# A change to a kernel

A Trainium2 kernel in raw Bass. Each change is traced through the code before it is run; then its result is given, and at the end why.

## The inputs

From the reference program:

~~~python
D_MODEL = 2048
BATCH = 1
SEQ = 256
DEPTH = 2
DEC_BATCH = 8
DEC_SEQ = 4
PAST_LEN = 2048
PAGE_SIZE = 128
EXPAND = 2
D_INNER = EXPAND * D_MODEL
N_AB = (DEPTH + 1) // 2
N_C = DEPTH // 2
CHUNK = 64
EPS = 1e-6
GLA_WIDTH = D_INNER // 2
GLA_HEADS = 4
GLA_DK = GLA_WIDTH // 2 // GLA_HEADS
GLA_DV = GLA_WIDTH // GLA_HEADS
GLA_QK = GLA_HEADS * GLA_DK
GLA_LOWRANK = 16
GLA_GATE_TEMP = 16.0
ML_WIDTH = D_INNER // 2
ML_HEADS = 4
ML_DK = ML_WIDTH // 2 // ML_HEADS
ML_DV = ML_WIDTH // ML_HEADS
ML_QK = ML_HEADS * ML_DK
ML_CONV = 4
AB_SPLITS = (GLA_QK, GLA_QK, GLA_WIDTH, GLA_WIDTH, GLA_LOWRANK,
             ML_QK, ML_QK, ML_WIDTH, ML_WIDTH, ML_WIDTH, ML_HEADS, ML_HEADS)
AB_IN = 2 * GLA_QK + 2 * GLA_WIDTH + GLA_LOWRANK + 2 * ML_QK + 3 * ML_WIDTH + 2 * ML_HEADS
SSD_HEAD_DIM = 64
SSD_HEADS = D_INNER // SSD_HEAD_DIM
SSD_GROUPS = 8
SSD_HPG = SSD_HEADS // SSD_GROUPS
SSD_STATE = 128
SSD_CONV = 4
SSD_CONV_DIM = D_INNER + 2 * SSD_GROUPS * SSD_STATE
~~~

The reference program's inputs, by name, type and shape:

~~~text
x_prompt: float32 [1, 256, 2048]
x_sample: float32 [8, 4, 2048]
state_gla: float32 [1, 8, 4, 256, 512]
state_mlstm_c: float32 [1, 8, 4, 256, 512]
state_mlstm_n: float32 [1, 8, 4, 256]
state_mlstm_m: float32 [1, 8, 4]
state_mlstm_conv: float32 [1, 8, 3, 2048]
state_ssm: float32 [1, 8, 64, 64, 128]
state_ssm_conv: float32 [1, 8, 3, 6144]
norm_ab: float32 [1, 2048]
w_in_ab: float32 [1, 2048, 14360]
gla_w_a2: float32 [1, 16, 1024]
gla_b_a: float32 [1, 1024]
gla_norm: float32 [1, 2048]
mlstm_conv_w: float32 [1, 4, 2048]
mlstm_conv_b: float32 [1, 2048]
mlstm_b_i: float32 [1, 4]
mlstm_b_f: float32 [1, 4]
mlstm_norm: float32 [1, 2048]
w_out_ab: float32 [1, 4096, 2048]
norm_c: float32 [1, 2048]
w_in_c: float32 [1, 2048, 10304]
ssd_conv_w: float32 [1, 4, 6144]
ssd_conv_b: float32 [1, 6144]
ssd_dt_bias: float32 [1, 64]
ssd_a_log: float32 [1, 64]
ssd_d: float32 [1, 64]
ssd_norm: float32 [1, 4096]
w_out_c: float32 [1, 4096, 2048]
final_norm: float32 [2048]
~~~

## The kernel

This version passes the check below. Parts that the changes do not touch are left out, as marked.

~~~python
from contextlib import ExitStack
import concourse.bass as bass
import numpy as np
from concourse import mybir
from concourse.alu_op_type import AluOpType as ALU
F32 = mybir.dt.float32
F32R = mybir.dt.float32r
U32 = mybir.dt.uint32
ACT = mybir.ActivationFunctionType
P = 128
D = 2048
TP, NB, TD = 256, 8, 4
TS = NB * TD
PAIR = 2 * TD
T = TP + TS
S0 = TP
KT = D // P
HD = 4
DK, DV = 256, 512
GW = 256
UK = 4
UNITS = 4
# ... lines 23 to 25 left out
SSD_H, SSD_P, SSD_N, SSD_G = 64, 64, 128, 8
# ... lines 27 to 34 left out
        self.eng, self.sem, self.n = eng, sem, 0
# ... lines 36 to 57 left out
        self.fold = sb("fold", [P, TS])
# ... lines 59 to 68 left out
def load_unit(sp, core, ws, quad, j, src):
    sp.wait_ge(ws["split"], quad * UNITS + (j + 1))
    sp.sem_inc(ws["turns"], 1)
    sp.dma_start(core.w_raw[:, j % RAW], src).then_inc(ws["arrived"][j % RAW], 16)
# ... lines 73 to 109 left out
class NormJob:
    def __init__(self, core, sem, tag, xT, wcol, sq, var, r, tmp, y=None):
        self.core, self.xT, self.wcol, self.y = core, xT, wcol, y
        self.sq, self.var, self.r, self.tmp = sq, var, r, tmp
        self.ready, self.squared, self.scaled, self.high, self.var_ok, self.r0, self.done, self.sq_free, self.total = (
            sem(f"{tag}_{n}") for n in "x_ready squared scaled high variance r_first normed sq_free total".split())
        self.root = sem(f"{tag}_root")
        self.stored = [sem(f"{tag}_x_stored{q}") for q in range(KT // 4)]
    def store(self, sp, dst, q):
        sp.wait_ge(self.ready, 4 * q + 4)
        sp.dma_start(dst[:, 4 * q:4 * q + 4], self.xT[:, 4 * q:4 * q + 4]).then_inc(self.stored[q], 16)
# ... lines 121 to 197 left out
def setup(nc, core, io, scr, ws, gw):
    with ExitStack() as tmp:
        sb = lambda n, s, d=F32: core.sb(n, s, d, tmp)
        sem = lambda n: nc.alloc_semaphore(name="su_" + n)
# ... lines 202 to 214 left out
        rows = lambda ap: ap.rearrange("o (t c) -> (o t) c", c=P)
# ... lines 216 to 223 left out
        def _(sp):
# ... lines 225 to 235 left out
        def _(pool):
# ... lines 237 to 272 left out
            for src, slot, row in plan[6:]:
                pool.dma_start(par[row:row + src.shape[0], slot], src).then_inc(p_in_pool, 16)
            wv = io["w_in_ab"][0].rearrange("(k p) c -> p k c", p=P)
            for c, src, n in ((0, 6144, 16), (32, 14352, 4), (64, 14356, 4)):
                pool.dma_start(gw[0][:, :, c:c + n], wv[:, :, src:src + n]).then_inc(gw_in, 16)
        @block.vector
        def _(dve):
# ... lines 280 to 291 left out
            def masks_and_parameters():
# ... lines 293 to 305 left out
                st.then_wait(dve.tensor_copy(core.fold[:], core.ident[:, 0:TS]))
                for q in range(1, 4):
                    st.then_wait(dve.tensor_tensor(core.fold[:], core.fold[:], core.ident[:, TS * q:TS * q + TS], ALU.add))
# ... lines 309 to 320 left out
        def _(act):
            st = Steps(act, act_s)
            for src, slot, row in plan[:6]:
                act.dma_start(par[row:row + src.shape[0], slot], src).then_inc(p_in, 16)
# ... lines 325 to 332 left out
        def _(pe):
# ... lines 334 to 361 left out
        self.core, self.io, self.out, self.scr, self.g = core, io, out, scr, g
# ... lines 363 to 409 left out
        core, B = self.core, self.core.bank
# ... lines 411 to 432 left out
        core, g, B = self.core, self.g, self.core.bank
# ... lines 434 to 489 left out
UPD = 16
def ab_mixers(nc, core, io, out, scr, g, ws):
    with ExitStack() as tmp:
        sb = lambda n, s, d=F32: core.sb(n, s, d, tmp)
        sem = lambda n: nc.alloc_semaphore(name="ab_" + n)
# ... lines 495 to 500 left out
        state = sb("state", [P, NB, 2, DV])
# ... lines 502 to 508 left out
        v3, k3m = sb("v3", [P, DV], F32R), sb("k3m", [P, 2, DK], F32R)
# ... lines 510 to 519 left out
        dec = sb("decay", [P, 2, NB])
        wn, cw, ncur, acur = sb("norm_w", [P, 4]), sb("conv_w", [P, 4, 5]), sb("n_cur", [P, 2, NB]), sb("a_cur", [P, 3])
        tail = sb("conv_tail", [P, 4, 27])
        names = ("gb_in gb_used proj_free gates_taken qk_used e0 e_exp e_exps e_tanh ml_conv ml_rows_in ml_rows_used tail_rows tail_turned "
                 "tail_copied tail_out att att_done v_turned v_rows k_turned k_rows k_rest den den_read o_psum o_out o_sq rms var_ok r_first "
                 "pstate pstate_out pstate_stored n_psum n_done n_stored upd upd_done o_ready o_stored tanh_o arg dexp states state_rows q_wide "
                 "tanh_z sq_sum dve act pool_w").split()
        s = {n: sem(n) for n in names}
        st_in = [sem(f"state_in{b}") for b in range(NB)]
        st_out = [sem(f"state_out{b}") for b in range(NB)]
        tmp.close()
        with ExitStack() as over:
            g0 = Gates0(core, sem, io, out, scr, g, over, ahead, gap)
        op = OutProj(core, sem, io, scr, ws, False, 0)
        *bufs, _ = rest_buffers(core, "oa", tmp, False, skip)
        gw = sb("out_dt_w", [P, KT, 64])
        cqf = cq[:].rearrange("p m c -> p (m c)")
        op.place([cqf[:, c:c + 2 * T].rearrange("p (m t) -> p m t", t=T) for c in (0, 2 * T)] + [Ek[:], kf[:]], *bufs[:2])
        rest = OutRest(nc, core, sem, io, out, scr, op, gw, *bufs[2:], None)
        block = tmp.enter_context(nc.Block())
        B = core.bank
# ... lines 541 to 547 stand in the diff
            return 6160 + (h * DK, 1024 + h * DK, 2048 + h * DV, 2048 + GW + h * DV, 4096 + h * DV, 4096 + GW + h * DV,
                           6144 + h * DV, 6144 + GW + h * DV)[gr]
        def turns(eng, written_out=False):
            yield (0, 0, 0, None, None, None)
# ... lines 552 to 565 left out
        def load_head(sp, ml, h, q0, first=0):
            for gr in range(first, 8 if ml else 6):
                c0 = source(ml, h, gr)
                for j in range(UNITS):
                    load_unit(sp, core, ws, q0 + gr, j, wv[:, UK * j:UK * j + UK, bass.ds(c0, GW)])
        @block.sync
        def _(sp):
# ... lines 573 to 602 left out
            rest.sync(sp)
        def pool_wait(pool, sm, value):
            pool.wait_ge(sm, value)
            pool.sem_inc(s["pool_w"], 1)
# ... lines 607 to 617 stand in the diff
            pool.dma_start(gb, scr["gcum"][:, bass.ds(h * 2, 2), :]).then_inc(s["gb_in"], 16)
        def load_rows(pool, h):
            if isinstance(h, int) and h == 0:
                pool_wait(pool, s["gb_used"], 4)
            else:
                pool_wait(pool, s["ml_rows_used"], h)
            pool.dma_start(mlb[:], scr["ml_rows"][bass.ds(h, 1), :].partition_broadcast(P)).then_inc(s["ml_rows_in"], 16)
        def scan_dmas(pool, ml, h, H, next_state, next_rows=None):
            if ml:
                pool_wait(pool, s["tail_copied"], h + 1)
                for k, c0 in ((0, 0), (1, 1024)):
                    pool.dma_start(out["mcv_p"][0, 0][:, bass.ds(h * DK + c0, DK)], tailr[0:3, k * DK:(k + 1) * DK]
                                   ).then_inc(s["tail_out"], 16)
                    pool.dma_start(out["mcv_s"][0].rearrange("b t c -> (b t) c")[:, bass.ds(h * DK + c0, DK)],
                                   tailr[3:27, k * DK:(k + 1) * DK]).then_inc(s["tail_out"], 16)
            dst = out["mc_p" if ml else "gla_p"][0, 0]
            pool_wait(pool, s["pstate_out"], H + 1)
            pool.dma_start(dst[bass.ds(h, 1)].rearrange("o (k p) v -> p (o k) v", p=P), pst[:]).then_inc(s["pstate_stored"], 16)
            if ml:
                pool_wait(pool, s["n_done"], h + 1)
                pool.dma_start(out["mn_p"][0, 0][bass.ds(h, 1)], npr).then_inc(s["n_stored"], 16)
                pool.dma_start(out["mn_s"][0].rearrange("b h k -> b (h k)")[:, bass.ds(h * DK, DK)], nout
                               ).then_inc(s["n_stored"], 16)
            pool_wait(pool, s["o_ready"], H + 1)
# ... lines 642 to 660 stand in the diff
            load_rows(pool, 0)
            scan_dmas(pool, 0, 3, 3, (1, 0))
            with pool.Fori(0, 3) as h:
# ... lines 664 to 670 stand in the diff
            pool_wait(pool, s["tail_out"], 64 * 4)
            rest.gpsimd(pool)
        def sample_att(pe, keys, queries):
            for kt in range(2):
                for g in range(4):
                    c = S0 + PAIR * g - 3 * PAIR
                    i = pe.matmul(B[4][TS * g:TS * g + TS, 384:416], keys[:, kt, c:c + TS], queries[:, kt], start=kt == 0, stop=kt == 1)
            return i
        def t_att(pe, ml, h, H):
            pe.wait_ge(s["e0"], H + 1)
            pe.wait_ge(s["upd_done"], H * UPD + 4)
            if not ml:
# ... lines 683 to 685 left out
                for row, n, col, kb, kc, qc in blocks:
                    for kt in range(2):
                        pe.matmul(B[4][row:row + n, col:col + 64], kb[:, kt, kc:kc + n], DD[:, kt, qc:qc + 64],
                                  start=kt == 0, stop=kt == 1)
                sample_att(pe, Ek[:], DD[:, :, G_QI + S0:G_QI + T]).then_inc(s["att"], 1)
            else:
                qv, kv = DD[:, :, 0:T], DD[:, :, T:2 * T]
                for c0, c1, i0, i1, j0 in ((0, 256, 0, 256, 0), (256, 384, 128, 256, 128)):
                    for kt in range(2):
                        pe.matmul(B[4][:, c0:c1], kv[:, kt, j0:j0 + P], qv[:, kt, i0:i1], start=kt == 0, stop=kt == 1)
# ... lines 696 to 705 left out
        def t_krows(pe, ml, h, H):
            pe.wait_ge(s["v_rows"], H + 1)
            for j in range(2):
                for kt in range(2):
                    pe.transpose(B[5][:, (2 * j + kt) * P:(2 * j + kt + 1) * P], kf[:, kt, j * P:(j + 1) * P], core.ident[:])
            for kt in range(2):
                i = pe.transpose(B[6][:, kt * P:(kt + 1) * P], ks4[:, kt], core.ident[:])
            i.then_inc(s["k_turned"], 1)
            pe.wait_ge(s["att_done"], H + 1)
            if ml:
                mm = lambda *a, **k: pe.matmul(*a, skip_group_check=True, **k)
                mm(B[4][:, 0:256], core.ones[:], att[:, 0:256], start=True, stop=False)
                mm(B[4][:, 128:256], core.ones[:], att[:, 256:384], start=False, stop=False)
                mm(B[4][:, S0:T], core.ones[:], att[:, 384:416], start=False, stop=False)
                for kt in range(2):
                    i = mm(B[4][:, S0:T], core.ones[:], qn[:, kt], start=False, stop=kt == 1)
# ... lines 722 to 729 left out
        def t_states(pe, ml, h, H):
            pe.wait_ge(s["q_wide"], H + 1)
            for half in range(2):
                for kt in range(2):
# ... lines 734 to 740 stand in the diff
        def t_pv(pe, ml, h, H):
            pe.wait_ge(s["k_rows"], H + 1)
            if ml:
                pe.wait_ge(s["den_read"], h + 1)
            pe.wait_ge(s["state_rows"], H + 1)
            mm = lambda *a, **k: pe.matmul(*a, skip_group_check=True, **k)
            for f in range(4):
                bk, c = B[4 + f], slice(f * P, (f + 1) * P)
                mm(bk[:, 0:256], vrow[:, 0, c], att[:, 0:256], start=True, stop=False)
                mm(bk[:, 128:256], vrow[:, 1, c], att[:, 256:384], start=False, stop=False)
                mm(bk[:, S0:T], vs[:, c], att[:, 384:416], start=False, stop=False)
                mm(bk[:, S0:T], state_rows(ml)[:, c], core.fold[:], start=False, stop=True).then_inc(s["o_psum"], 1)
        def t_rms(pe, ml, h, H):
            pe.wait_ge(s["o_out"], H * 4 + 4)
            for kt in range(2):
                for j in range(2):
                    i = pe.matmul(B[4 + kt][:, :], krow[:, j, kt * P:(kt + 1) * P], vrow[:, j, :], start=j == 0, stop=j == 1)
            i.then_inc(s["pstate"], 1)
            if ml:
                pe.matmul(B[7][0:1, 0:DK], core.ones[:, 0:1], krow[:, 0, :], start=True, stop=False)
                pe.matmul(B[7][0:1, 0:DK], core.ones[:, 0:1], krow[:, 1, :], start=False, stop=True)
                pe.matmul(B[7][0:NB, DK:2 * DK], core.pseg[:], kfull[:], start=True, stop=True
# ... lines 763 to 781 stand in the diff
        def t_tail(pe, h):
            pe.wait_ge(s["tail_rows"], h + 1)
            pe.wait_ge(s["upd_done"], (h + 4) * UPD + 4)
            for k in range(4):
# ... lines 786 to 793 stand in the diff
                    t_tail(pe, h)
                if i < 4:
                    t_part(pe, i, 1, h, H)
                if i < 2:
                    pe.wait_ge(s["proj_free"], NQ + i + 1)
                else:
                    pe.wait_ge(op.summed, i - 1)
                for j in range(UNITS):
# ... lines 802 to 808 stand in the diff
            for ml, h, q0, sml, sh, H in turns(pe, True):
                if ml is None:
                    t_out(pe, sh, H)
                    continue
                slots = 8 if ml or sml else 6
                for i in range(slots):
                    if ml is not None:
                        pe.wait_ge(s["proj_free"], q0 + i + 1)
                    for j in range(UNITS):
                        if ml is not None:
# ... lines 819 to 828 stand in the diff
                        t_part(pe, i, sml, sh, H)
        def a_evac(act, ml, h, q0, i):
            H = h + (4 if ml else 0)
            act.wait_ge(ws["used"], (q0 + i) * UNITS + 2 * UNITS)
            hz = isinstance(h, int) and h == 0
# ... lines 834 to 860 left out
        def a_part(act, slot, ml, h, H, st):
            if slot == 0:
# ... lines 863 to 866 left out
                act.activation(v3[:], B[7][:, :], ACT.Copy)
# ... lines 868 to 871 left out
                if not (isinstance(H, int) and H == 0):
# ... lines 873 to 880 left out
            if slot == 2:
                if not ml:
                    for f in range(4):
                        act.wait_ge(s["o_psum"], H * 4 + (f + 1))
                        if f == 0 and not (isinstance(H, int) and H == 0):
# ... lines 886 to 891 left out
            if slot == 3:
                act.wait_ge(s["pstate"], H + 1)
                if not (isinstance(H, int) and H == 0):
# ... lines 895 to 911 left out
        def _(act):
            st = Steps(act, s["act"])
            act.sem_inc(s["proj_free"], 2)
            for ml, h, q0, sml, sh, H in turns(act):
                st.restart()
                if ml is None:
                    a_out(act, sh, H, st)
                    continue
                slots = 8 if ml or sml else 6
                for i in range(slots):
                    for j in range(UNITS):
                        if ml is not None:
                            split_hi_unit(act, core, ws, q0 + i + 1, j)
                        if sml is None:
# ... lines 926 to 934 left out
                    if sml is not None and i < (8 if sml else 6):
                        a_part(act, i, sml, sh, H, st)
                if ml == 0:
                    act.wait_ge(s["upd_done"], h * UPD + 4)
                    act.activation(dec[:], samples2(gb[:, :, S0:T])[:, :, :, TD - 1], ACT.Exp, scale=1.0 / 16
# ... lines 940 to 985 left out
        def v_ml_start(dve, h, st):
# ... lines 987 to 996 left out
            st.then_wait(dve.tensor_copy(ncur[:], g["nT"][:, bass.ds(h * 2, 2), :]))
            st.then_wait(dve.tensor_copy(acur[:], g["acol"][:, :, bass.ds(h, 1)].rearrange("p j o -> p (j o)")))
            if not (isinstance(h, int) and h == 0):
# ... lines 1000 to 1015 left out
        def v_ml_args(dve, h):
            dve.wait_ge(s["ml_rows_in"], h * 16 + 16)
            dve.wait_ge(s["o_out"], h * 4 + 16)
            for c0, c1, i0, rows, j in ((0, 256, 0, slice(0, P), 0), (256, 384, 128, slice(0, P), 1), (384, 416, S0, slice(0, P), 2)):
                ins = dve.tensor_scalar(Dm[rows, c0:c1], mlb[rows, R_NM + i0:R_NM + i0 + c1 - c0], acur[rows, j:j + 1], 0.0,
# ... lines 1021 to 1032 left out
        def v_ml_factors(dve, h, st):
# ... lines 1034 to 1038 left out
            for kt in range(2):
                dve.tensor_tensor(samples(qn[:, kt]), samples(qe[:, kt]), ncur[:, kt].unsqueeze(2).broadcast_to([P, NB, TD]), ALU.mult)
# ... lines 1041 to 1045 left out
        def v_tail(dve, h):
            dve.wait_ge(s["tail_turned"], h + 1)
            if not (isinstance(h, int) and h == 0):
                dve.wait_ge(s["tail_out"], h * 64)
            dve.tensor_copy(tailr, B[7][0:27, :]).then_inc(s["tail_copied"], 1)
        def v_part(dve, slot, ml, h, H, st):
            if slot == 0:
# ... lines 1053 to 1055 left out
                else:
# ... lines 1057 to 1060 left out
                    for c, col in enumerate((0, 64, 256, 320)):
                        rows = slice(64 * (c % 2), 64 * (c % 2) + 64)
                        dve.copy_predicated(att[rows, col:col + CH], tri[rows, rows], B[4][rows, col:col + CH])
# ... lines 1064 to 1070 left out
                st.then_wait(dve.tensor_scalar(wn[:], core.parT[:, bass.ds(h * 4 + c0, 4)], 0.5, None, ALU.mult))
            if slot == 1:
# ... lines 1073 to 1076 left out
                dve.tensor_tensor(k3m[:], B[6][:, 0:DK].unsqueeze(1).broadcast_to([P, 2, DK]),
# ... lines 1078 to 1092 left out
            if slot == 3:
# ... lines 1094 to 1100 left out
                if ml:
                    dve.wait_ge(s["n_psum"], h + 1)
                    if not (isinstance(h, int) and h == 0):
                        dve.wait_ge(s["n_stored"], h * 32)
                    dve.tensor_copy(npr, B[7][0:1, 0:DK])
                    dve.scalar_tensor_tensor(nout, g["nrow"][:, bass.ds(h * DK, DK)], g["dcol"][:, bass.ds(h, 1)],
                                             B[7][0:NB, DK:2 * DK], ALU.mult, ALU.add).then_inc(s["n_done"], 1)
                dve.wait_ge(s["r_first"], H + 1)
                st.then_wait(rsqrt_newton(dve, r[:], var[:], t1[:], st))
                for f in range(4):
# ... lines 1111 to 1124 stand in the diff
                op.low_o(dve, c)
            for i in range(OG):
                if i < 4:
                    v_part(dve, i, 1, h, H, st)
                for j in range(UNITS):
# ... lines 1130 to 1136 stand in the diff
            rest.vector(dve)
        @block.vector
        def _(dve):
            st = Steps(dve, s["dve"])
            dve.sem_inc(s["upd_done"], 4)
            dve.memset(att[:], 0.0)
            st.then_wait(dve.memset(cq[:, :, 0:3], 0.0))
            for ml, h, q0, sml, sh, H in turns(dve):
                st.restart()
                if ml is None:
                    v_out(dve, sh, H, st)
                    continue
                if sml is None:
                    g0.vector(dve, None, st)
                for i in range(8 if ml or sml else 6):
                    for j in range(UNITS):
                        if ml is not None:
# ... lines 1154 to 1163 stand in the diff
                            v_gla_factors(dve, h, st)
                        if ml == 0 and (i, j) == (5, 2):
                            v_stacks(dve, ml, h, h, st)
# ... lines 1167 to 1180 left out
                    if sml is not None and i < 4:
                        if i == 0 and sml:
                            v_tail(dve, sh)
                        v_part(dve, i, sml, sh, H, st)
# ... lines 1185 to 1187 left out
                if ml:
                    dve.wait_ge(s["upd_done"], h * UPD + (4 * UPD + 4))
                    st.then_wait(dve.tensor_copy(dec[:], mlb[:, R_DEC:R_N].unsqueeze(1).broadcast_to([P, 2, NB])))
# ... lines 1191 to 1193 left out
OG = D // GW
class OutProj:
    def __init__(self, core, sem, io, scr, ws, last, par0):
        self.core, self.ws, self.last, self.par0 = core, ws, last, par0
# ... lines 1198 to 1208 left out
    def load_weights(self, sp, n, j):
        half, og = (n // OG, n % OG) if isinstance(n, int) else (1, n - OG)
        k = KT * half + UK * j
        load_unit(sp, self.core, self.ws, n + self.q0, j, self.w[:, k:k + UK, bass.ds(og * GW, GW)])
    def chunk(self, c):
        hi, lo = (self.core.xn_hi, self.core.xn_lo) if c < 4 else (self.o2_hi, self.o2_lo)
        k = slice(4 * (c % 4), 4 * (c % 4) + 4)
# ... lines 1216 to 1233 left out
    def project(self, pe, n, j):
        c = self.core
        hi, lo = (c.xn_hi, c.xn_lo) if isinstance(n, int) and n < OG else (self.o2_hi, self.o2_lo)
        if isinstance(n, int) and n % OG == 0:
            pe.wait_ge(self.o_split, j + 4 * (n // OG) + 1)
        par = (n + self.par0) % 2 if isinstance(n, int) else None
# ... lines 1240 to 1247 left out
class OutRest:
    def __init__(self, nc, core, sem, io, out, scr, op, gw, xT, sq, var, r, t1, rows):
        self.nc, self.core, self.io, self.out, self.scr, self.op, self.gw = nc, core, io, out, scr, op, gw
        self.last, self.q0, self.xT, self.sq = op.last, op.q0 + OG, xT, sq
        self.rows = rows
# ... lines 1253 to 1261 left out
    def sync(self, sp):
# ... lines 1263 to 1269 left out
        if self.last:
            for f in range(4):
                for j in range(3):
                    n = 3 * f + j
                    sp.wait_ge(self.y_rows[n % 2], n // 2 + 1)
                    if j < 2:
                        sp.dma_start(out["y_p"][0, j * P:(j + 1) * P, f * 512:(f + 1) * 512], self.rows[:, n % self.RS]
# ... lines 1277 to 1307 left out
        core, norm = self.core, self.norm
        B = core.bank
# ... lines 1310 to 1327 left out
        core = self.core
# ... lines 1329 to 1338 left out
    def raw_rows(self, act, f):
        for j in range(3):
# ... lines 1341 to 1343 left out
            act.activation(self.rows[0:k, n], self.core.bank[5 + j][0:k, :], ACT.Copy).then_inc(self.raw, 1)
# ... lines 1345 to 1349 left out
    def rows_out(self, eng, scaled, n):
        k = P if n % 3 < 2 else TS
        if n < 9:
            eng.wait_ge(self.raw, n + 1)
            src = self.rows[0:k, n]
        else:
            eng.wait_ge(self.turned, n + 1)
            src = self.core.bank[5 + n % 3][0:k, :]
        scaled(self.rows[0:k, n], src, self.norm.r[0:k, 2 * (n % 3):2 * (n % 3) + 1]).then_inc(self.y_rows[n % 2], 1)
    def a_squares(self, act, tiles, n):
        norm = self.norm
        for i in range(2):
# ... lines 1362 to 1365 left out
            act.activation(self.sq[:, slot:slot + 1], self.xT[:, bass.ds(n + i, 1)], ACT.Square).then_inc(norm.squared, 1)
    def scalar(self, act):
        core, ws, q0, norm = self.core, self.op.ws, self.q0, self.norm
# ... lines 1369 to 1406 left out
        core, ws, q0, norm = self.core, self.op.ws, self.q0, self.norm
# ... lines 1408 to 1444 left out
    return o2_hi, o2_lo, xT, sq, var, r, t1, (sb("rows", [P, 12, 512]) if last else None)
# ... lines 1446 to 1450 left out
        self.core, self.io, self.scr, self.g = core, io, scr, g
# ... lines 1452 to 1485 left out
        core, B = self.core, self.core.bank
# ... lines 1487 to 1500 left out
        core, g, B = self.core, self.g, self.core.bank
# ... lines 1502 to 1543 left out
def ssd_mixer(nc, core, io, out, scr, g, ws):
    with ExitStack() as tmp:
        sb = lambda n, s, d=F32: core.sb("ssd_" + n, s, d, tmp)
        sem = lambda n: nc.alloc_semaphore(name="ssd_" + n)
# ... lines 1548 to 1551 left out
        PP = sb("decay", [P, 8, 416])
# ... lines 1553 to 1557 left out
        state, stT = sb("state", [P, NB, 4, SSD_N]), sb("state_turned", [P, 2, 512])
        z = sb("z", [P, 4, T])
        stack, bstack = sb("x_stack", [P, 4, P]), sb("b_stack", [P, 96])
        xw3, xsr = sb("xw3", [96, 512], F32R), sb("x_sample_rows", [P, 512])
# ... lines 1562 to 1569 left out
        irows = spare[:, 1024:1536]
# ... lines 1571 to 1581 left out
        st_in, st_out = [sem(f"state_in{i}") for i in range(2)], [sem(f"state_out{i}") for i in range(2)]
# ... lines 1583 to 1589 left out
        rest = OutRest(nc, core, sem, io, out, scr, op, None, *bufs[2:], rows)
        block = tmp.enter_context(nc.Block())
        B = core.bank
# ... lines 1593 to 1649 left out
        def _(sp):
# ... lines 1651 to 1676 left out
        def pool_wait(pool, sm, value):
            pool.wait_ge(sm, value)
            pool.sem_inc(s["pool_w"], 1)
        rows_of = lambda ap: ap.rearrange("b h p n -> b (h p) n")
        ssm_in, ssm_out = rows_of(io["state_ssm"][0]), rows_of(out["ssm_s"][0])
        def load_state(pool, gg, half):
            for b in range(4 * half, 4 * half + 4):
                pool.dma_start(state[:, b], ssm_in[b, bass.ds(gg * 512, 512), :].rearrange("(q p) n -> p q n", p=P)
                               ).then_inc(st_in[half], 16)
        def store_state(pool, gg, half):
            pool_wait(pool, s["upd"], gg * 8 + (4 * half + 4))
            for b in range(4 * half, 4 * half + 4):
                pool.dma_start(ssm_out[b, bass.ds(gg * 512, 512), :].rearrange("(q p) n -> p q n", p=P), state[:, b]
                               ).then_inc(st_out[half], 16)
        def load_nb(pool, gg):
            pool.dma_start(nb[:], scr["negc"][bass.ds(gg * 8, 8), :].partition_broadcast(P)).then_inc(s["nb_in"], 16)
        def load_we(pool, gg):
            v = scr["we"].rearrange("(a two) t -> two a t", two=2)
            for hh in range(2):
                pool.dma_start(we[64 * hh:64 * hh + 64], v[hh, bass.ds(gg * 4, 4), :].partition_broadcast(64)).then_inc(s["we_in"], 16)
        def store_tails(pool, gg):
            pool_wait(pool, free[0], at("tail_bc", gg - 1)[1] + 1)
            cs = out["scv_s"][0].rearrange("b t c -> (b t) c")
            for o, rows in ((out["scv_p"][0, 0], slice(0, 3)), (cs, slice(3, 27))):
                pool.dma_start(o[:, bass.ds(gg * 512, 512)], tailr[rows, 0:512]).then_inc(s["tail_out"], 16)
                for i in range(2):
                    pool.dma_start(o[:, bass.ds(gg * P + 4096 + 1024 * i, P)], tailr[rows, 512 + P * i:640 + P * i]
                                   ).then_inc(s["tail_out"], 16)
        def pool_scan(pool, G, nxt):
            for half in range(2):
                store_state(pool, G, half)
                if nxt is not None:
                    pool_wait(pool, st_out[half], nxt * 64)
                    load_state(pool, nxt, half)
            if nxt is not None:
                pool_wait(pool, s["we_used"], nxt)
                load_we(pool, nxt)
            pool_wait(pool, s["pst_out"], G + 1)
            pool.dma_start(rows_of(out["ssm_p"][0])[0, bass.ds(G * 512, 512), :].rearrange("(q p) n -> p q n", p=P), pst[:]
                           ).then_inc(s["pst_stored"], 16)
            if nxt is not None:
                store_tails(pool, nxt)
                pool_wait(pool, full[0], at("rms", G)[1] + 1)
                load_nb(pool, nxt)
            pool_wait(pool, s["o_ready"], G + 1)
            pool.dma_start(scr["oT"][:, bass.ds(G * 4, 4)], y[:]).then_inc(s["o_stored"], 16)
        @block.gpsimd
        def _(pool):
# ... lines 1725 to 1727 left out
            load_state(pool, 0, 0)
            load_state(pool, 0, 1)
# ... lines 1730 to 1733 left out
            pool_wait(pool, st_out[0], 64 * NG)
            pool_wait(pool, st_out[1], 64 * NG)
            pool_wait(pool, s["pst_stored"], 16 * NG)
            pool_wait(pool, s["o_stored"], 16 * NG)
            pool_wait(pool, s["tail_out"], 96 * NG)
            rest.gpsimd(pool)
        mm = lambda pe, *a, **k: pe.matmul(*a, skip_group_check=True, **k)
        def t_cb(pe, G):
# ... lines 1742 to 1744 left out
            mm(pe, bk[:, 0:256], bt[:, 0:P], ct[:, 0:TP], start=True, stop=True)
            mm(pe, bk[:, 256:384], bt[:, P:TP], ct[:, P:TP], start=True, stop=True)
            mm(pe, bk[96:128, 384:416], bt[:, S0:T], ct[:, S0:T], start=True, stop=True).then_inc(full_, 1)
# ... lines 1748 to 1768 left out
        def t_state(pe, b, G):
            bk, full_ = fill(f"st{b}")
            wait_free(pe, f"st{b}", G)
            pe.wait_ge(st_in[b // 4], G * 64 + 64)
            for q in range(4):
                i = pe.transpose(bk[:, q * P:(q + 1) * P], state[:, b, q], core.ident[:])
            i.then_inc(full_, 1)
        def t_inter(pe, half, G):
            bk, full_ = fill("inter")
            if half == 0:
                wait_free(pe, "inter", G)
            wait_read(pe, f"st{4 * half + 3}", G)
            for g_ in range(4):
                i = pe.matmul(bk[TS * g_:TS * g_ + TS, :], cwide[:, TS * (4 * half + g_):TS * (4 * half + g_) + TS], turned[g_], start=half == 0, stop=half == 1)
            i.then_inc(full_ if half else s["st_used"], 1)
        def t_update(pe, i, G):
            bk, full_ = fill(f"u{i}")
            wait_free(pe, f"u{i}", G)
            if i == 0:
                wait_read(pe, "brow", G)
            q, half = i % 4, i // 4
            pe.matmul(bk[:, :], xw3[:, q * P:(q + 1) * P], b3m[:, 4 * half:4 * half + 4].rearrange("p b n -> p (b n)"),
                      start=True, stop=True).then_inc(full_, 1)
# ... lines 1792 to 1800 left out
        def t_y(pe, q, G):
# ... lines 1802 to 1807 left out
            halves = [(slice(64 * hh, 64 * hh + 64), 2 * q + hh, slice(128 * q + 64 * hh, 128 * q + 64 * hh + 64)) for hh in range(2)]
            for o, h, c in halves:
                mm(pe, bk[o, 0:256], xdt[:, 0, c], PP[:, h, 0:256], start=True, stop=False)
# ... lines 1811 to 1818 stand in the diff
            bk, full_ = fill(job)
            wait_free(pe, job, gg - 1)
            pe.wait_ge(s["tails"], gg + 1)
            for i, t in enumerate((range(4), range(4, 6))[part]):
# ... lines 1823 to 1829 left out
        T_STEPS = {0: ("x0", "x1"), 1: ("stack", "cb"), 2: ("brow", "st0"), 3: ("st1", "st2"),
                   4: ("st3",), 5: ("u0", "u1", "in0"), 6: ("u2", "u3"), 7: ("st4", "st5"), 8: ("st6",),
                   9: ("st7",), 10: ("u4", "u5", "in1"), 11: ("u6", "u7"), 12: ("y0",), 13: ("pstate", "y1"),
                   14: ("y2",), 15: ("y3",), 18: ("rms",)}
        def t_step(pe, k, G):
            for job in T_STEPS.get(k, ()):
# ... lines 1836 to 1851 left out
                elif job[0] == "u":
                    t_update(pe, int(job[1:]), G)
# ... lines 1854 to 1868 left out
        def _(pe):
# ... lines 1870 to 1891 left out
        def left_over(gg, k):
            return isinstance(gg, int) and gg == NG - 1 and k == 19
# ... lines 1894 to 1907 left out
        def a_step(act, k, G, st):
            if k == 1:
                bk = wait_full(act, "stack", G)
                act.activation(xw3[:], bk[0:96, :], ACT.Copy)
                act.activation(xsr[96:128], bk[96:128, :], ACT.Copy).then_inc(free[at("stack", 0)[0]], 1)
# ... lines 1913 to 1915 left out
            for b in {2: (0,), 3: (1, 2), 4: (3,), 7: (4, 5), 8: (6,), 9: (7,)}.get(k, ()):
# ... lines 1917 to 1925 left out
                for q in range(4):
                    ins = act.activation(state[:, b, q], state[:, b, q], ACT.Copy, scale=we[:, q, e:e + 1])
                if b % 4 == 3:
                    ins.then_inc(s["decayed"], 1)
            if k in (5, 6):
                for q in ((0, 1), (2, 3))[k - 5]:
                    act.wait_ge(s["args"], G * 4 + (q + 1))
                    act.activation(PP[:, 2 * q:2 * q + 2], PP[:, 2 * q:2 * q + 2], ACT.Exp).then_inc(s["exps"], 1)
# ... lines 1934 to 1978 left out
        def _(act):
# ... lines 1980 to 2072 left out
        def v_update(dve, i, G, st):
            q, half = i % 4, i // 4
            bk = wait_full(dve, f"u{i}", G)
            if q == 0:
                dve.wait_ge(s["decayed"], G * 2 + half + 1)
            S = state[:, 4 * half:4 * half + 4, q]
            dve.tensor_tensor(S, S, bk[:].rearrange("p (b n) -> p b n", n=P), ALU.add).then_inc(s["upd"], 1)
            dve.wait_ge(s["upd"], G * 8 + (i + 1))
            dve.sem_inc(free[at(f"u{i}", 0)[0]], 1)
# ... lines 2082 to 2089 left out
        def v_step(dve, k, G, st):
            if k == 0:
                dve.wait_ge(s["gated"], G * 4)
                dve.tensor_copy(cc[:], g["cols"][:, :, bass.ds(G * 8, 8)])
                dve.tensor_scalar(wn[:], core.parT[:, bass.ds(G * 4 + C_SN, 4)], 0.5, None, ALU.mult)
                st.then_wait(dve.tensor_copy(dd[:], core.parT[:, bass.ds(G * 4 + C_D, 4)]))
                v_x(dve, 0, G)
                v_x(dve, 1, G)
            if k == 1:
# ... lines 2099 to 2105 left out
                dve.tensor_tensor(xsr[96:128].rearrange("p (h c) -> p h c", c=64), xsr[96:128].rearrange("p (h c) -> p h c", c=64),
# ... lines 2107 to 2117 left out
            for i in {5: (0, 1), 6: (2, 3), 10: (4, 5), 11: (6, 7)}.get(k, ()):
                v_update(dve, i, G, st)
# ... lines 2120 to 2125 left out
            if k == 11:
                bk = wait_full(dve, "inter", G)
                dve.tensor_tensor(irows.rearrange("p (h c) -> p h c", c=64), bk[:].rearrange("p (h c) -> p h c", c=64),
# ... lines 2129 to 2166 left out
        def _(dve):
# ... lines 2168 to 2171 left out
            for gg, G in turns(dve):
# ... lines 2173 to 2178 left out
                for i in range(SL):
                    for j in range(UNITS):
# ... lines 2181 to 2184 left out
                        if G is None:
                            g1.vector(dve, 4 * i + j, st)
                            if 4 * i + j == 6:
# ... lines 2188 to 2193 stand in the diff
                            v_prep(dve, 4 * i + j, gg, st)
def program(nc, io, out):
    with ExitStack() as ctx:
        ctx.enter_context(nc.allow_non_contiguous_dma(reason="a few columns of gates"))
        core = Core(nc, ctx)
# ... lines 2199 to 2223 left out
def kernel(**inputs):
# ... lines 2225 to 2235 left out
    return tuple(got[f"out_{n}"] for n, _ in _OUTS)
~~~

## The check

Each version is built for the chip and then run in the instruction-level simulator with its race detector on. The run must end, and the outputs must be finite and agree with the reference within bounds. A version can fail by a data race, a semaphore race, a deadlock, NaN or inf, wrong values, a read of memory that it has not written, or a refusal by the build. The simulator fills memory that was never written with NaN and refuses most reads of bytes that still belong to an earlier tile. The race detector takes semaphore waits and drains, with what follows from them, as order. Queue order serves between TensorE's matmuls and transposes, except in the row-tile case below; on another engine it does not order a compute instruction's write after an earlier compute instruction's read, whatever the distance. It also counts as data races, when nothing orders them, two engines on one PSUM bank and 32-partition quadrant, reads included; two matmuls from different row tiles of one tiling mode into one bank and quadrant; and two Pool instructions in which different Q7 cores both read or both write the same 16 partitions, the cores being counted from each operand's start partition. A wait on an engine's compute instruction covers its earlier compute instructions. Most reads of SBUF or PSUM bytes last written under another tensor's name are refused, padding included.

## Change 1, to the kernel above

~~~diff
--- before.py
+++ after.py
@@ -541,7 +541,7 @@
         proj_banks = [(B[0], B[1]), (B[2], B[3])]
         wv = io["w_in_ab"][0].rearrange("(k p) c -> p k c", p=P)
         NQ = 4 * 6 + 4 * 8
-        ORDER = tuple(range(0, NB, 2)) + tuple(range(1, NB, 2))
+        SETS = UPD // 4
         def source(ml, h, gr):
             if not ml:
                 return (h * DK, 1024 + h * DK, 2048 + h * DV, 2048 + GW + h * DV, 4096 + h * DV, 4096 + GW + h * DV)[gr]
@@ -607,11 +607,19 @@
         sg_in, sg_out = io["state_gla"][0], out["gla_s"][0]
         sm_in, sm_out = io["state_mlstm_c"][0], out["mc_s"][0]
         tiles_of = lambda ap: ap.rearrange("o (k p) v -> p (o k) v", p=P)
-        def load_state(pool, ml, h, H, b):
-            src = (sm_in if ml else sg_in)[b, bass.ds(h, 1)]
-            if not (isinstance(H, int) and H == 0):
-                pool_wait(pool, st_out[b], H * 16)
-            pool.dma_start(state[:, b], tiles_of(src)).then_inc(st_in[b], 16)
+        def load_states(pool, ml, h, H, n):
+            half, kt = n // 2, n % 2
+            for b in range(half, NB, 2):
+                if not (isinstance(H, int) and H == 0):
+                    pool_wait(pool, st_out[b], H * 32 + (16 * kt - 16))
+                src = tiles_of((sm_in if ml else sg_in)[b, bass.ds(h, 1)])
+                pool.dma_start(state[:, b, kt], src[:, kt]).then_inc(st_in[b], 16)
+        def store_states(pool, ml, h, H, n):
+            half, kt = n // 2, n % 2
+            for g, b in enumerate(range(half, NB, 2)):
+                pool_wait(pool, s["upd_done"], H * UPD + (4 * n + g + 1 + 4))
+                dst = tiles_of((sm_out if ml else sg_out)[b, bass.ds(h, 1)])
+                pool.dma_start(dst[:, kt], state[:, b, kt]).then_inc(st_out[b], 16)
         def load_gates(pool, h):
             if not (isinstance(h, int) and h == 0):
                 pool_wait(pool, s["gb_used"], h)
@@ -642,19 +650,19 @@
             pool.dma_start(scr["oT"][:, bass.ds(H * 4, 4)], oT[:]).then_inc(s["o_stored"], 16)
             if next_rows is not None:
                 load_rows(pool, next_rows)
-            for b in ORDER:
-                pool_wait(pool, s["upd_done"], H * UPD + (8 * (b % 2) + 4 + b // 2 + 1 + 4))
-                pool.dma_start(tiles_of((sm_out if ml else sg_out)[b, bass.ds(h, 1)]), state[:, b]).then_inc(st_out[b], 16)
+            for n in range(SETS):
+                store_states(pool, ml, h, H, n)
+                if next_state is not None and n > 0:
+                    load_states(pool, *next_state, H + 1, n - 1)
             if next_state is not None:
-                for b in ORDER:
-                    load_state(pool, *next_state, H + 1, b)
+                load_states(pool, *next_state, H + 1, SETS - 1)
         @block.gpsimd
         def _(pool):
             g0.gpsimd(pool)
             load_gates(pool, 0)
             pool_wait(pool, g0.done, 1)
-            for b in range(NB):
-                load_state(pool, 0, 0, 0, b)
+            for n in range(SETS):
+                load_states(pool, 0, 0, 0, n)
             with pool.Fori(0, 3) as h:
                 load_gates(pool, h + 1)
                 scan_dmas(pool, 0, h, h, (0, h + 1))
@@ -664,7 +672,7 @@
                 scan_dmas(pool, 1, h, h + 4, (1, h + 1), h + 1)
             scan_dmas(pool, 1, 3, 7, None)
             for b in range(NB):
-                pool_wait(pool, st_out[b], 16 * 8)
+                pool_wait(pool, st_out[b], 32 * 8)
             pool_wait(pool, s["o_stored"], 16 * 8)
             pool_wait(pool, s["pstate_stored"], 16 * 8)
             pool_wait(pool, s["n_stored"], 32 * 4)
@@ -734,7 +742,7 @@
                     for g in range(4):
                         b = 4 * half + g
                         if kt == 0:
-                            pe.wait_ge(st_in[b], H * 16 + 16)
+                            pe.wait_ge(st_in[b], H * 32 + 32)
                         i = pe.matmul(B[7][TS * g:TS * g + TS, :], q_wide(ml)[:, kt, TS * b:TS * b + TS], state[:, b, kt],
                                       start=half == 0 and kt == 0, stop=half == 1 and kt == 1)
             i.then_inc(s["states"], 1)
@@ -763,19 +771,18 @@
                           ).then_inc(s["n_psum"], 1)
             pe.wait_ge(s["sq_sum"], H + 1)
             pe.matmul(B[6][:, 0:T], core.ones[:], sq[:, 0], start=True, stop=True).then_inc(s["rms"], 1)
-        def t_update(pe, ml, h, H, i0, i1):
-            if i0 == 0:
+        def t_update(pe, ml, h, H, n):
+            if n == 0:
                 pe.wait_ge(s["pstate_out"], H + 1)
                 pe.wait_ge(s["var_ok"], H + 1)
                 if ml:
                     pe.wait_ge(s["n_done"], h + 1)
-            for n in range(-(-i0 // 4), -(-i1 // 4)):
-                half, kt = n // 2, n % 2
-                pe.wait_ge(s["upd_done"], H * UPD + (4 * n + 4))
-                for g in range(4):
-                    rows = slice(TS * g, TS * g + TS)
-                    i = pe.matmul(B[4 + g][:, :], k3m[rows, half, kt * P:(kt + 1) * P], v3[rows, :], start=True, stop=True)
-                i.then_inc(s["upd"], 1)
+            half, kt = n // 2, n % 2
+            pe.wait_ge(s["upd_done"], H * UPD + (4 * n + 4))
+            for g in range(4):
+                rows = slice(TS * g, TS * g + TS)
+                i = pe.matmul(B[4 + g][:, :], k3m[rows, half, kt * P:(kt + 1) * P], v3[rows, :], start=True, stop=True)
+            i.then_inc(s["upd"], 1)
         def t_part(pe, slot, ml, h, H):
             first = (t_att, t_krows, t_pv, t_rms)
             first[slot](pe, ml, h, H)
@@ -786,8 +793,11 @@
                 i = pe.transpose(B[7][0:27, k * P:(k + 1) * P], tail[:, k], core.ident[:])
             i.then_inc(s["tail_turned"], 1)
         def update_at(i, j):
-            t = (i - 3) * UNITS + j - 1
-            return t if 0 <= t < UPD else None
+            return i - 3 if 3 <= i < 3 + SETS and j == 1 else None
+        def update_set(ml, i, j):
+            if ml:
+                return i - 4 if i >= 4 and j == 1 else None
+            return 2 * (i - 4) + j // 2 if 4 <= i < 6 and j % 2 else None
         def t_out(pe, h, H):
             for i in range(OG):
                 if i == 0:
@@ -802,7 +812,7 @@
                     op.project(pe, i, j)
                     u = update_at(i, j)
                     if u is not None:
-                        t_update(pe, 1, h, H, u, u + 1)
+                        t_update(pe, 1, h, H, u)
             rest.tensor(pe)
         @block.tensor
         def _(pe):
@@ -819,10 +829,9 @@
                             project_unit(pe, core, ws, q0 + i, j, core.xn_hi, core.xn_lo, 0, proj_banks[i % 2], True, True)
                         if sml is None:
                             g0.tensor(pe, (i, j))
-                        if sml is not None and 4 <= i < (8 if sml else 6):
-                            n = UPD // ((4 if sml else 2) * UNITS)
-                            u0 = ((i - 4) * UNITS + j) * n
-                            t_update(pe, sml, sh, H, u0, u0 + n)
+                        u = update_set(sml, i, j) if sml is not None else None
+                        if u is not None:
+                            t_update(pe, sml, sh, H, u)
                     if sml is not None and i < 4:
                         if i == 0 and sml:
                             t_tail(pe, sh)
@@ -1111,14 +1120,13 @@
                     ins = dve.scalar_tensor_tensor(oT[:, f], oT[:, f], wn[:, f:f + 1], r[:], ALU.mult, ALU.mult)
                 st.then_wait(ins)
                 dve.tensor_tensor(oT[:], oT[:], tz, ALU.mult).then_inc(s["o_ready"], 1)
-        def v_update(dve, H, i0, i1):
-            for n in range(-(-i0 // 4), -(-i1 // 4)):
-                half, kt = n // 2, n % 2
-                dve.wait_ge(s["upd"], H * (UPD // 4) + (n + 1))
-                for g in range(4):
-                    b = 2 * g + half
-                    dve.scalar_tensor_tensor(state[:, b, kt], state[:, b, kt], dec[:, kt, b:b + 1], B[4 + g][:, :],
-                                             ALU.mult, ALU.add).then_inc(s["upd_done"], 1)
+        def v_update(dve, H, n):
+            half, kt = n // 2, n % 2
+            dve.wait_ge(s["upd"], H * SETS + (n + 1))
+            for g in range(4):
+                b = 2 * g + half
+                dve.scalar_tensor_tensor(state[:, b, kt], state[:, b, kt], dec[:, kt, b:b + 1], B[4 + g][:, :],
+                                         ALU.mult, ALU.add).then_inc(s["upd_done"], 1)
         def v_out(dve, h, H, st):
             v_tail(dve, h)
             for c in range(4):
@@ -1130,7 +1138,7 @@
                     split_lo_unit(dve, core, ws, NQ + i + 1, j)
                     u = update_at(i, j)
                     if u is not None:
-                        v_update(dve, H, u, u + 1)
+                        v_update(dve, H, u)
                     if i == OG - 1:
                         op.low_o(dve, 4 + j)
                 op.add_half(dve, i)
@@ -1154,10 +1162,9 @@
                             split_lo_unit(dve, core, ws, q0 + i + 1, j)
                         if sml is None:
                             g0.vector(dve, (i, j), st)
-                        if sml is not None and 4 <= i < (8 if sml else 6):
-                            n = UPD // ((4 if sml else 2) * UNITS)
-                            u0 = ((i - 4) * UNITS + j) * n
-                            v_update(dve, H, u0, u0 + n)
+                        u = update_set(sml, i, j) if sml is not None else None
+                        if u is not None:
+                            v_update(dve, H, u)
                         if ml == 0 and (i, j) == (4, 1):
                             v_gla_differences(dve, h)
                         if ml == 0 and (i, j) == (5, 1):
@@ -1811,8 +1818,9 @@
             for o, h, c in halves:
                 mm(pe, bk[o, 128:256], xdt[:, 1, c], PP[:, h, 256:384], start=False, stop=True)
             for o, h, c in halves:
-                mm(pe, bk[o, S0:T], xsr[96:128, c], PP[96:128, h, 384:416], start=True, stop=False)
-            i = mm(pe, bk[:, S0:T], irows[:, q * P:(q + 1) * P], core.fold[:], start=False, stop=True)
+                mm(pe, bk[o, S0:T], xsr[:, c], PP[:, h, 384:416], start=True, stop=False)
+            for o, h, c in halves:
+                i = mm(pe, bk[o, S0:T], irows[:, c], core.fold[:], start=False, stop=True)
             i.then_inc(full_, 1)
         def t_tail(pe, part, gg):
             job = ("tail_x", "tail_bc")[part]
@@ -2188,6 +2196,7 @@
                                 dve.wait_ge(g1.done, 1)
                                 dve.memset(cbm[0:96, 384:416], 0.0)
                                 dve.memset(PP[0:96, :, 384:416], 0.0)
+                                dve.memset(xsr[0:96], 0.0)
                         if G is not None and i + j > 0 and not left_over(gg, 4 * i + j):
                             v_step(dve, 4 * i + j, G, st)
                         if gg is not None:
~~~

### Trace

1. Hunks, in order.
- `ORDER` becomes `SETS = UPD // 4`, which is 4.
- `load_state` becomes `load_states`/`store_states`: a set `n` is half `n // 2`, `kt = n % 2`, over four samples b. Touches `state[:, b, kt]`, `st_in[b]`, `st_out[b]`, `upd_done`.
- `scan_dmas` interleaves stores and next-head loads. The prologue loads by sets, and the closing wait is `32 * 8`.
- `t_states` waits for `H * 32 + 32` on `st_in[b]`.
- `t_update`, `update_at`, `update_set`, `v_update` and their callers take a set index; banks 4 to 7, `upd`, `upd_done`.
- SSD `t_y`: sample matmuls contract all 128 rows of `xsr` and `PP`, and the `irows` matmul splits into two 64-column pieces.
- SSD vector: `dve.memset(xsr[0:96], 0.0)`.

2. Update schedule. For ml, `i - 4 if i >= 4 and j == 1` gives n = 0, 1, 2, 3 at i = 4..7, since slots is 8. For GLA, (4,1), (4,3), (5,1), (5,3) give 0, 1, 2, 3. In the output phase, `i - 3 if 3 <= i < 3 + SETS and j == 1` gives 0..3 at i = 3..6; the old `t = (i - 3) * 4 + j - 1` began its sets at t = 0, 4, 8, 12, which are the same places. Every head still makes 4 `upd` increments and 16 of `upd_done`.

3. Could the later GLA places deadlock? PE at (i, j) projects the unit, then runs `t_update`; DVE at (i, j) has split the unit of i + 1, then waits `s["upd"], H * SETS + (n + 1)`. PE needs the split of slot i, done a slot earlier, and `upd_done >= H*16 + 4n + 4`, met with the initial 4 by the previous set. For H = 0: n = 0 needs 4, n = 3 needs 16, and DVE has then reached 4 + 12 = 16. No cycle appears here. DVE now runs `v_stacks` at (5,2) before set 3 at (5,3), where the old code ran set 3 ahead of it at (5,2). The body of `v_stacks` is left out, so whether it waits on that set is not printed.

4. Store gates. `H * UPD + (4 * n + g + 1 + 4)` with b = half + 2g. DVE writes b = 2g + half in order g within set n, so its increment number in the head is 4n + g + 1, plus 4 initial. For n = 1, g = 0, H = 0 the wait is 9: 4 initial, 4 of set 0, then b = 0 with kt = 1. This matches. The source `state[:, b, kt]` is a [128, 512] block and `dst[:, kt]` of `p (o k) v` is the same shape, so the operands are legal for a DMA.

5. `st_in`. Two loads per b and head, 16 each, and `t_states` waits for `H * 32 + 32`, the full count. Could a load for head H + 1 bring the count up early? Its issue follows a store gated on `upd_done` of head H; that update follows PE's `upd`, issued after `t_states` of that head had waited for the full value. So no next-head increment can meet that wait. It closes.

6. `st_out`. Suspicion: does the wait before a load name one particular store? Per b and head there are two stores, kt 0 and kt 1, each `.then_inc(st_out[b], 16)`. The load waits `pool_wait(pool, st_out[b], H * 32 + (16 * kt - 16))`, where H is already the next head.
Trip h = 0, loading H = 1:
- n = 0: stores of b = 0, 2, 4, 6, kt 0 are issued. No load, since `n > 0` is false.
- n = 1: stores of b = 0, 2, 4, 6, kt 1 are issued. They wait only on `upd_done` 9..12. Then `load_states(..., 0)` waits st_out[0] >= 32 + (0 - 16) = 16.
At that wait both stores of b = 0 are outstanding on the same semaphore: 16 from kt 0 and 16 from kt 1. The wait for 16 is the halfway value.

7. Does anything make the kt 0 store finish before the kt 1 store is issued? `upd_done` comes from DVE's arithmetic on another block of `state` and needs no `st_out`. Pool meets no wait on `st_out[0]` between the two stores. Pool queue order is issue order only: the Trainium skill, in DMA: Bandwidth & Descriptors, says DMAs through one engine are not ordered in their writes, that nothing orders them across the 16 engines, and that with two DMAs in flight on one semaphore an intermediate value does not tell which transfer landed. So 16 can come from kt 1 alone, or from a mixture.

8. What follows. Pool then issues the load into `state[:, 0, 0]` while the store reading `state[:, 0, 0]` may be unfinished. The root is a wait that different increments can meet. The same holds at n = 3, where `load_states(..., 2)` waits for the halfway value on the odd b after both their stores. A middle trip, H = 4 to 5, asks for 5 * 32 - 16 = 144: four full heads give 128, then either of two stores gives the next 16. The kt = 1 loads wait for full counts, 32 at H = 1, and are sound; so is the closing `32 * 8` = 256.

9. Is the pattern the same as the former one? Formerly each b had one store per head and the load waited `H * 16`, naming every store issued so far. Elsewhere multi-DMA semaphores are waited at totals, such as `st_out[half], nxt * 64` after four 16s per half. The halfway wait is new.

10. SSD `t_y`. `xsr[0:96]` is zeroed by DVE and rows 96:128 by ACT's copy. The memset stands in the setup block beside the zeroing of `PP[0:96, :, 384:416]`, before any `v_step`. ACT's `Exp` covers all of PP, making 1 of a 0 there; `cbm[0:96, 384:416]` is zeroed too, but the product that would use it is left out. The zero rows of `xsr` make those products vanish provided PP is finite. The split `irows` matmuls write `bk[o, S0:T]`, each half opened by its own `start=True` over its two quadrants, then `start=False`. The PSUM page's rule, zero region by bank and written quadrants, keeps the halves apart. Nothing later in the group adds to columns 0:256. `irows[:, c]` with c = 128q + 64hh covers the old 128 columns. No fault appears.

11. Weighing. Schedules, shapes and totals hold; the SSD rewrite appears sound as far as printed. The certain defect is the halfway wait of steps 6 and 7, reached in the first GLA head on every schedule: two unordered 16-increments can meet one wait for 16. The early load in step 8 is its consequence. The forecast is a semaphore race on `st_out[b]`, with a data race on `state` as the nearest alternative.

Verdict before the run: it fails with a semaphore race (chance of passing: 9 in 100).

### Result

The version failed with a semaphore race.

~~~text
SemaphoreRace: Pool (I-1647) waits for semaphore $168 ab_state_out0 >= 16, which can be met by Pool (I-1578) (incremented it to 16) and also by Pool (I-1614) (incremented it to 32): on hardware the wait may pass after either.
~~~

## Trying a fix

Steps 6 and 7 found it: Pool's wait I-1647 for `ab_state_out0` >= 16 is the H = 1, kt 0 load of b = 0; I-1578, reaching 16, and I-1614, reaching 32, are its kt 0 and kt 1 stores. Loading set `n - 1` before storing set `n` leaves one store outstanding.

~~~diff
--- before.py
+++ after.py
@@ -652,7 +652,7 @@
                 load_rows(pool, next_rows)
             for n in range(SETS):
-                store_states(pool, ml, h, H, n)
                 if next_state is not None and n > 0:
                     load_states(pool, *next_state, H + 1, n - 1)
+                store_states(pool, ml, h, H, n)
             if next_state is not None:
                 load_states(pool, *next_state, H + 1, SETS - 1)
~~~

Each kt 0 load now waits before its kt 1 store is issued: 16 can come only from kt 0, and that later increment follows the wait. Each kt 1 load then needs 32, both stores; later heads repeat this from a full multiple of 32. No semaphore is added, and stores depend on no next-head load, so no cycle appears. The remaining risk is a hidden fault, likely around the unprinted `v_stacks` or the SSD zero rows. Chance of passing: 83 in 100.

The patched version passed the check.

The run confirms that the reordered loop passes the simulator's check; it was not run on a chip. The patch cures the fault. It gives up an overlap: in Pool's queue the stores of set `n` now follow the loads of set `n - 1` and their waits on `st_out`, though no store waits for a load to complete. With a semaphore per `kt`, the former order could keep both stores of a sample in flight together.

## Why change 1 failed

A wait that either of two unordered increments can meet is a race; the message itself shows this rule. An increment that the wait does not count is safe when it is ordered after the wait, as the kt 1 store's now is, or after the increments that the wait counts. The earlier kernel was protected by one store per sample and head, with a load wait of `H * 16` for all of them.

Within one ring a later packet's write comes after an earlier packet's read, but nothing is ordered across engines, so a load that rode other engines than the store might overwrite bytes that the store has yet to read. The Trainium skill's DMA page reports stale data from such sharing; for this kernel, not run.

The trace in hindsight. Steps 6 and 7 decided it, and the later trip in step 8 also recounts. Step 3 left the body of `v_stacks` open, and step 10 rested partly on left-out lines about `PP`; the patched version keeps both changes, so the check's result settles them in the simulator only. The early load into `state`, named as a consequence, is absent from the patched version, since each load there waits for every store issued so far on its sample's semaphore.

To carry over. When one DMA per semaphore is split into two on the same semaphore, recheck every wait for a value below the total issued by then: unless the second transfer's increment is ordered after that wait or after the first transfer's increment, the halfway value names neither transfer. A wait between the two issues on something else gives that order only when what it waits for itself follows the first increment or the wait in question; `upd_done` here follows neither.
